# A change to a kernel

A Trainium2 kernel in raw Bass. Each change is traced through the code before it is run; then its result is given, and at the end why.

## The inputs

From the reference program:

~~~python
D_MODEL = 2048
BATCH = 1
SEQ = 256
DEPTH = 2
CTX_LEN = 256
GRID_W = 64
HEAD_DIM = 128
N_HEADS = (D_MODEL // 2) // HEAD_DIM
N_KV_HEADS = N_HEADS // 4
GQA_GROUP = N_HEADS // N_KV_HEADS
Q_WIDTH = N_HEADS * HEAD_DIM
KV_WIDTH = N_KV_HEADS * HEAD_DIM
N_FOURIER_GROUPS = 4
FOURIER_WIDTH = D_MODEL // 2
FOURIER_GROUP_DIM = FOURIER_WIDTH // N_FOURIER_GROUPS
EVEN_IN_WIDTH = FOURIER_WIDTH + Q_WIDTH + 2 * KV_WIDTH
EVEN_MIX_WIDTH = FOURIER_WIDTH + Q_WIDTH
WINDOW = 128
BLOCK = 128
ATTN_SCALE = HEAD_DIM ** -0.5
ROPE_THETA = 10000.0
ROPE_AXIS_DIM = HEAD_DIM // 2
CONV_WIDTH = 3
CONV_DIM = D_MODEL
D_FF = 4 * D_MODEL
N_MOD = 6
NORM_EPS = 1e-6
NEG_INF = -1e30
kernel_name = "hybrid_fourier_swa_shortconv_dit"
_drawn_inputs = setup_inputs
def setup_inputs(seed: int = 0) -> dict:
    key = jax.random.key(seed)
    ks = jax.random.split(key, 16)
    n_att = (DEPTH + 1) // 2
    n_conv = DEPTH // 2
    def nrm(k, shape, fan_in):
        return jax.random.normal(k, shape, jnp.float32) * fan_in ** -0.5
    return {
        "x": jax.random.normal(ks[0], (BATCH, SEQ, D_MODEL), jnp.float32),
        "c": jax.random.normal(ks[1], (BATCH, D_MODEL), jnp.float32),
        "ctx": jax.random.normal(ks[2], (BATCH, CTX_LEN, D_MODEL), jnp.float32),
        "c_ctx": jax.random.normal(ks[3], (D_MODEL,), jnp.float32),
        "w_mod": nrm(ks[4], (DEPTH, D_MODEL, N_MOD * D_MODEL), D_MODEL),
        "b_mod": 0.01 * jax.random.normal(ks[5], (DEPTH, N_MOD * D_MODEL), jnp.float32),
        "norm_gains": 1.0 + 0.01 * jax.random.normal(ks[6], (DEPTH, 4, D_MODEL), jnp.float32),
        "att_w_in": nrm(ks[7], (n_att, D_MODEL, EVEN_IN_WIDTH), D_MODEL),
        "att_sink": jax.random.normal(ks[8], (n_att, N_HEADS), jnp.float32),
        "att_w_out": nrm(ks[9], (n_att, EVEN_MIX_WIDTH, D_MODEL), EVEN_MIX_WIDTH),
        "conv_w_in": nrm(ks[10], (n_conv, D_MODEL, 3 * CONV_DIM), D_MODEL),
        "conv_w": nrm(ks[11], (n_conv, CONV_WIDTH, CONV_DIM), CONV_WIDTH),
        "conv_w_out": nrm(ks[12], (n_conv, CONV_DIM, D_MODEL), CONV_DIM),
        "mlp_w1": nrm(ks[13], (DEPTH, D_MODEL, D_FF), D_MODEL),
        "mlp_w2": nrm(ks[14], (DEPTH, D_FF, D_MODEL), D_FF),
    }
def setup_inputs(seed=0):
    import zlib
    import numpy as np
    out = dict(_drawn_inputs(seed))
    spreads = {}
    factors = {'b_mod': 2.704, 'norm_gains': 3.884, 'att_sink': 8.0}
    for name, (base, spread) in spreads.items():
        noise = np.random.default_rng([zlib.crc32(name.encode()), seed]).standard_normal(out[name].shape)
        drawn = base * np.exp(spread * noise) if base else spread * noise
        out[name] = __import__('jax').numpy.asarray(drawn.astype(out[name].dtype))
    for name, factor in factors.items():
        out[name] = (out[name] * factor).astype(out[name].dtype)
    return out
~~~

## The kernel

This version passes the check below. Parts that the changes do not touch are left out, as marked.

~~~python
from contextlib import ExitStack
import concourse.bass as bass
from concourse import mybir
F32 = mybir.dt.float32
F32R = mybir.dt.float32r
ALU = mybir.AluOpType
ACT = mybir.ActivationFunctionType
AX_X = mybir.AxisListType.X
RADD = bass.bass_isa.ReduceOp.add
P = 128
D = 2048
T = 256
KC = D // P
GW = 512
SLOTS = 4
CPS = 2
SL = KC // CPS
# ... lines 18 to 30 left out
ATT_COLS = (1024, 1536, 2048, 0, 512)
PG_MLP = (9, 57)
PG_CONV, PG_CO = 41, 53
W_KV, W_F = 2 * SL, 3 * SL
def slab_of(pg):
    return SL * pg
UNITS = [(0, 4, 0), (0, 4, 1), (0, 3, 0), (0, 2, 0), (0, 2, 1), (0, 3, 1), (0, 5, 0),
         (1, 0, 0), (1, 0, 1), (1, 1, 0), (1, 1, 1), (1, 2, 0), (0, 5, 1), (1, 2, 1),
# ... lines 39 to 44 stand in the diff
GATES = (3, 4, 6, 11, 12, 13, 18, 19)
U_WO, U_MLP0, U_CO, U_MLP1 = 5, 6, 17, 18
PAIRS = KC // 2
UNIT_AT = ((0,), (1,), (), (), (), (2,), (3,), ())
UNIT_EARLY = ((0, ((0,), (1,), (), (2,), (), (3,), (4,), ())), (5, ((0,), (1,), (), (2,), (), (3,), (4,), ())),
              (10, ((0,), (1,), (2,), (), (3,), (4,), (5,), ())), (16, ()))
def sums_before(pg):
    return 2 * pg - 1
def by_tokens(pg):
    return PG_F <= pg < PG_WO + 4 or PG_CO <= pg < PG_CO + 4 or any(
        pg0 <= pg < pg0 + 32 and (pg - pg0) % 8 >= 4 for pg0 in PG_MLP)
def copies_before(pg):
    return 2 * sum(1 for g in range(pg) if g != PG_KV and not by_tokens(g))
def halves_before(pg):
    return pg - (pg > PG_KV)
def pooled_before(un):
    if isinstance(un, int):
        return un - POOL_FIRST - sum(1 for c in COLUMN_UNITS if c < un)
    return un - (POOL_FIRST + 1)
def masks_before(un):
    return pooled_before(un) - sum(1 for g in GATES if POOL_FIRST <= g < un)
# ... lines 66 to 70 left out
def backbone_program(nc, x_in, c_in, ctx_in, c_ctx, w_mod, b_mod, gains, att_w_in, sink, att_w_out,
                     conv_w_in, conv_w, conv_w_out, mlp_w1, mlp_w2, tables, out):
    with ExitStack() as ctx:
        def sb(name, shape, dt=F32):
            return ctx.enter_context(nc.sbuf_tensor(name, shape, dt))
        def sem(name):
            return ctx.enter_context(nc.semaphore(name))
# ... lines 78 to 93 left out
        diag = sb("diag", [P, 4, P])
        st = sb("st", [P, 64])
        junk = sb("junk", [P, GW])
        small = sb("small", [P, 400])
        vt = sb("vt", [P, 12 * KC])
# ... lines 99 to 101 left out
        der = sb("der", [P, KC])
# ... lines 103 to 106 left out
        ps = ctx.enter_context(nc.psum_tensor("ps", [P, 8, 512], F32))
        ident, ones = tab[:, 0:128], tab[:, 128:256]
# ... lines 109 to 128 left out
        first_row = diag[:, 2, :]
        yt = yf.rearrange("p (a d) -> p a d", a=2)
        ucs = (tuple(yf[:, 1024 + GW * m:1024 + GW * (m + 1)] for m in range(2)),
# ... lines 132 to 135 left out
        sqj = [ff[:, 2048 + GW * i:2048 + GW * (i + 1)] for i in range(4)]
        mt = [fq[:, 8 + 2 * i:10 + 2 * i, :] for i in range(2)]
        yy, zz, xz = (st[:, 8 * i:8 * i + 8] for i in range(3))
        yy2, zz2, xz2 = (st[:, 24 + 2 * i:26 + 2 * i] for i in range(3))
        sd_y, r_y, sd_x, r_x, n_x, part, n_c, sd_c, r_c = (st[:, 30 + 2 * i:32 + 2 * i] for i in range(9))
# ... lines 141 to 145 left out
        tab_landed, small_landed, x_landed, ctx_landed = (sem(n) for n in (
            "tab_landed", "small_landed", "x_landed", "ctx_landed"))
        w_landed = [sem(f"w_landed{i}") for i in range(SLOTS)]
        start_landed = [sem(f"start_landed{i}") for i in range(START_SLOTS)]
        m_landed = [sem(f"m_landed{i}") for i in range(2)]
        mix_landed = [sem(f"mix_landed{i}") for i in range(SLOTS)]
        late_landed = [sem(f"late_landed{i}") for i in range(LATE_SLOTS)]
        late_used = sem("late_used")
        mix_used, mix_copied, first_row_ready, columns_done, gate_spread, gate_step = (sem(n) for n in (
            "mix_used", "mix_copied", "first_row_ready", "columns_done", "gate_spread", "gate_step"))
        hi_ready, lo_ready, slab_used, m_used = (sem(n) for n in ("hi_ready", "lo_ready", "slab_used", "m_used"))
        half_done, kv_copied, b_copied, sum_done = (sem(n) for n in (
            "half_done", "kv_copied", "b_copied", "sum_done"))
        small_t, small_copied, silu_exp, silu_step, crs_ready, crs_zero, start_used = (sem(n) for n in (
            "small_t", "small_copied", "silu_exp", "silu_step", "crs_ready", "crs_zero", "start_used"))
        sink_b, sink_copied = sem("sink_b"), sem("sink_copied")
        x_t, x_copied, ctx_t, ctx_copied = (sem(n) for n in ("x_t", "x_copied", "ctx_t", "ctx_copied"))
        row_copied, row_t, modc_step = (sem(n) for n in ("row_copied", "row_t", "modc_step"))
        acc_zeroed, unit_summed, unit_masked, unit_read, mod_ready = (sem(n) for n in (
            "acc_zeroed", "unit_summed", "unit_masked", "unit_read", "mod_ready"))
        sq_ready, sd_ready, rstd_ready, diag_ready, u_t = (sem(n) for n in (
# ... lines 167 to 172 stand in the diff
        rope_swapped, rope_step, rope_done = (sem(n) for n in ("rope_swapped", "rope_step", "rope_done"))
        v_ready = sem("v_ready")
        s_done, masked, max_ready, negm_ready, p_ready, den_ready, rden_ready, pn_ready = (sem(n) for n in (
            "s_done", "masked", "max_ready", "negm_ready", "p_ready", "den_ready", "rden_ready", "pn_ready"))
        pt_done, pt_copied, pv_done, o_hi, o_ready = (sem(n) for n in (
            "pt_done", "pt_copied", "pv_done", "o_hi", "o_ready"))
        fa_done, fa_copied, fb_done, fb_hi, f_ready = (sem(n) for n in (
            "fa_done", "fa_copied", "fb_done", "fb_hi", "f_ready"))
        relu2_ready, h_hi, h_ready = (sem(n) for n in ("relu2_ready", "h_hi", "h_ready"))
        z_edges, z_ready, conv_step = (sem(n) for n in ("z_edges", "z_ready", "conv_step"))
        cv_ready, v_hi, conv_ready = sem("cv_ready"), sem("v_hi"), sem("conv_ready")
        out_stored = sem("out_stored")
# ... lines 185 to 191 left out
        def modc_col(what, which):
            return modc[:, what, :].rearrange("p (c w) -> p c w", w=2)[:, :, which:which + 1]
        def left(slot, half):
            return ps[:, 4 * slot + 2 * half:4 * slot + 2 * half + 2, 0:T]
        def right(slot, half):
            return ps[:, 4 * slot + 2 * half:4 * slot + 2 * half + 2, T:2 * T]
        def two_tiles(bank):
# ... lines 199 to 204 stand in the diff
        @block.sync
        def _(sp):
            def rows(t):
                return t.rearrange("(c p) -> c p", p=P)
            stage = acc[:, 0, :]
            sp.dma_start(tab[:, 0:TAB_FIRST], tables[:, 0:TAB_FIRST]).then_inc(tab_landed, 16)
            sp.dma_start(stage[0:16, 0:128], rows(c_in.rearrange("a d -> (a d)"))).then_inc(small_landed, 16)
# ... lines 212 to 226 left out
            def w_slab(wt, row0, col0, s):
                return wt[bass.ds(row0 + s * CPS * P, CPS * P), bass.ds(col0, GW)].rearrange("(c p) n -> p c n", p=P)
            def load_unit_slab(m, slot, l, k, col0):
                if not (isinstance(m, int) and m < 2):
                    sp.wait_ge(m_used, m - 1)
                sp.dma_start(mraw[:, slot, :], w_mod[l, bass.ds(k * P, P), bass.ds(col0, HALF)]).then_inc(m_landed[slot], 16)
# ... lines 233 to 240 left out
            def stage_loads(w0, wt, row0, col0, un, n_m, l, mcol, ahead, early=False, gate_un=None):
                for i in range(4):
                    source = ahead if i == 3 else out_slab((i + 1) * GW) if wt is None else group_slabs(
                        wt, row0, col0 + (i + 1) * GW)
                    k0, at = UNIT_EARLY[i] if early else (4 * i, UNIT_AT)
                    load_step(w0 + SL * (i + 1), source, first_slab(un) + k0, k0, l, mcol, at if n_m else ())
                    if gate_un is not None and i == 0:
                        gate_rows(gate_un)
            for w in range(START_SLABS):
# ... lines 250 to 261 left out
                if w == LOAD_CTX:
                    sp.dma_start(yt, ctx_in[0].rearrange("(a p) d -> p a d", p=P)).then_inc(ctx_landed, 16)
            wi = att_w_in[0]
            mcol = lambda un: UNITS[un][1] * D + UNITS[un][2] * HALF
            def load_rows(j, half):
# ... lines 267 to 270 left out
                col = (2 + 3 * i) * D + c0
                sp.dma_start(bias_row,
                             b_mod[l, col:col + HALF].unsqueeze(0).broadcast_to([P, HALF])).then_inc(rows_landed, 16)
# ... lines 274 to 323 left out
            def mlp_loads(l, u0, loop_units, ahead):
                w1, w2 = mlp_w1[l], mlp_w2[l]
                w0 = slab_of(PG_MLP[l])
# ... lines 327 to 352 left out
            for a in range(2):
                for b in range(4):
                    sp.wait_ge(x_step, 24 + 4 * a + b + 1)
# ... lines 356 to 359 left out
        def _(pe):
# ... lines 361 to 367 left out
            def turn_pair(src, d0, b, bank, turned):
                for c in range(2):
                    for a in range(2):
                        k = 2 * b + c
                        last = pe.matmul(ps[:, bank, c * T + a * P:c * T + (a + 1) * P], src[:, a, k * P:(k + 1) * P],
                                         diag[:, d0 + a, :], start=True, stop=True)
                last.then_inc(turned, 1)
# ... lines 375 to 382 left out
            def beside_slab(w):
                if 0 <= w - PE_TURN_CTX < 8:
                    i = w - PE_TURN_CTX
                    if i == 0:
                        pe.wait_ge(diag_ready, 1)
# ... lines 388 to 390 left out
                if 0 <= w - PE_TURN_X < 8:
                    i = w - PE_TURN_X
                    if i == 0:
                        pe.wait_ge(diag_ready, 2)
# ... lines 395 to 400 left out
            def group_slab(pg, slot, src, s):
                for half in range(2):
                    for c in range(CPS):
                        k = s * CPS + c
                        for m in (2 * half, 2 * half + 1):
                            cols = slice(c * GW + m * P, c * GW + (m + 1) * P)
# ... lines 407 to 413 left out
            def first_group_slab(s):
                pe.wait_ge(lo_ready, s + 1)
                pe.wait_ge(u_ready, s + 1)
# ... lines 417 to 440 left out
            def group(pg, slot, src, slab_waits=None, ahead=None):
                w0 = slab_of(pg)
                for s in range(SL):
                    if ahead is not None:
                        ahead(s)
                    pe.wait_ge(lo_ready, w0 + (s + 1))
# ... lines 447 to 449 left out
            def token_group(pg, slot, src, slab_waits, closing=False, order=tuple(range(SL)), src2=None):
                w0 = slab_of(pg)
                def products(s, a):
                    for c in range(CPS):
                        k = order[s] * CPS + c
                        left_src = src2 if src2 is not None and k >= KC // 2 else src
                        high = left_src[:, k, a * P:(a + 1) * P]
                        low = left_src[:, k, T + a * P:T + (a + 1) * P]
                        cols = slice(c * GW, (c + 1) * GW)
                        o = ps[:, 4 * slot + a, :]
                        first, final = s == 0 and c == 0, s == SL - 1 and c == CPS - 1
# ... lines 461 to 464 left out
                def slab_waits_all(s):
                    pe.wait_ge(lo_ready, w0 + (s + 1))
# ... lines 467 to 482 left out
            def group_kv():
                for s in range(SL):
                    pe.wait_ge(lo_ready, W_KV + s + 1)
                    pe.wait_ge(c_ready, s // 2 + 1)
                    for c in range(CPS):
                        k = s * CPS + c
                        for i, src in enumerate((u, h)):
                            for m in range(2):
                                cols = slice(c * GW + m * P, c * GW + (m + 1) * P)
# ... lines 492 to 497 left out
                            for a in range(2):
                                cols = slice(c * GW + 2 * P, (c + 1) * GW)
                                o = ps[:, 2 + i, a * T:(a + 1) * T]
                                high = src[:, k, a * P:(a + 1) * P]
                                low = src[:, k, T + a * P:T + (a + 1) * P]
# ... lines 503 to 507 left out
            def as_u_comes(base):
                return lambda s: pe.wait_ge(u_ready, base + s + 1)
# ... lines 510 to 515 left out
            def fourier_slab(i):
# ... lines 517 to 520 left out
                for a in range(2):
                    o = ps[:, 4 + a, :]
                    for c in range(CPS):
                        k = i % SL * CPS + c
                        high = u[:, k, a * P:(a + 1) * P]
                        low = u[:, k, T + a * P:T + (a + 1) * P]
                        cols = slice(c * GW, (c + 1) * GW)
# ... lines 528 to 650 left out
            for i in range(4):
                if i >= 2:
                    pe.wait_ge(sum_done, sums_before(PG_WO + i - 1))
                token_group(PG_WO + i, (PG_WO + i) % 2, u,
                            (out_waits, None, None, lambda s: sum_columns(U_WO) if s == 4 else None)[i], closing=(i == 3),
                            order=OUT_ORDER, src2=h)
            def turns(j, slot):
# ... lines 658 to 681 stand in the diff
            def mlp_groups(l):
                pg0, n0 = PG_MLP[l], 32 * l
                def quarter(q, opened=False):
                    for i in range(4):
                        if not (opened and i == 0):
                            pe.wait_ge(sum_done, q * 16 + sums_before(pg0 + i - 1))
                        start = opened and i == 0
                        group(q * 8 + (pg0 + i), (pg0 + i) % 2, u, as_u_comes((8, 24)[l]) if start else None,
                              turns(2 * l, (pg0 + 1) % 2) if start else None)
                    for i in range(4):
                        pe.wait_ge(sum_done, q * 16 + sums_before(pg0 + 4 + i - 1))
                        token_group(q * 8 + (pg0 + 4 + i), (pg0 + i) % 2, h, lambda s: pe.wait_ge(h_ready, q * 8 + (n0 + s + 1)),
# ... lines 694 to 699 left out
            for i in range(12):
                if i:
                    pe.wait_ge(sum_done, sums_before(PG_CONV + i - 1))
                group(PG_CONV + i, (PG_CONV + i) % 2, u, None if i else as_u_comes(16),
                      None if i else turns(1, (PG_CONV + 1) % 2))
# ... lines 705 to 713 left out
        def _(act):
            def hi(w, s):
                act.wait_ge(w_landed[s], w * 4 + (16 - 4 * s))
                if not (isinstance(w, int) and w < SLOTS):
                    act.wait_ge(slab_used, w - (SLOTS - 1))
                act.activation(whi[:, s, :], raw[:, s, :], ACT.Copy).then_inc(hi_ready, 1)
            def step(w, evict=None, after=None, closing=False):
                for s in range(2 if closing else SL):
                    if s == 3 and evict:
                        evict()
                    hi(w + s, s % SLOTS)
# ... lines 725 to 732 left out
            act.activation(sg[:, :], cT, ACT.Exp, scale=-1.0).then_inc(silu_exp, 1)
            act.wait_ge(silu_step, 3)
            act.wait_ge(crs_zero, 1)
            act.activation(crs[:, :, 0:2], cs[:, :].rearrange("p (w k) -> p k w", w=2), ACT.Copy).then_inc(crs_ready, 1)
            def square_rows(n, src, total):
                act.activation(ff[:, n % 2 * D:(n % 2 + 1) * D], src, ACT.Square, accum_out=total).then_inc(sq_ready, 1)
            def root(dst, total):
                act.activation(dst, total, ACT.Sqrt, bias=eps, scale=1.0 / D).then_inc(sd_ready, 1)
            def copy_row(hv):
# ... lines 742 to 747 left out
                act.activation(row[hv % 2].rearrange("p (m n) -> p m n", m=2), ps[:, bank:bank + 2, :],
                               ACT.Copy).then_inc(row_copied, 1)
            act.wait_ge(ctx_landed, 16)
            for a in range(2):
                square_rows(a, yt[:, a, :], n_c[:, a:a + 1])
# ... lines 753 to 760 left out
            for i in range(8):
                act.wait_ge(ctx_t, i + 1)
                act.activation(fq[:, 2 * i:2 * i + 2, :], two_tiles(6 + i % 2), ACT.Copy).then_inc(ctx_copied, 1)
# ... lines 764 to 767 left out
            def pair_high(n, src):
                b = n % PAIRS
                act.wait_ge(u_shifted, n + 1)
                act.activation(u[:, 2 * b:2 * b + 2, 0:T], src, ACT.Copy).then_inc(u_hi, 1)
# ... lines 772 to 777 left out
            def context_high(b):
                act.wait_ge(modc_step, 4)
                act.wait_ge(ctx_copied, 8)
                for c in range(4 * b, 4 * b + 4):
                    last = act.activation(fq[:, c, :], fq[:, c, :], ACT.Identity, scale=modc_col(0, 1)[:, c],
                                          bias=modc_col(1, 1)[:, c])
                last.then_inc(c_shifted, 1)
                act.wait_ge(c_shifted, b + 1)
                act.activation(h[:, 4 * b:4 * b + 4, 0:T], fq[:, 4 * b:4 * b + 4, :], ACT.Copy).then_inc(c_hi, 1)
            def right_halves(pg, slot, step_q=0):
                for half in range(2):
                    if half == 0:
                        act.wait_ge(half_done, step_q * 8 + (halves_before(pg) + 1))
                    else:
                        act.wait_ge(slab_used, step_q * 64 + (slab_of(pg) + SL))
# ... lines 793 to 795 left out
                    act.activation(tmp[half][:, :, :], right(slot, half), ACT.Copy).then_inc(b_copied, 1)
# ... lines 797 to 819 left out
            act.activation(kT[:, :, T:2 * T], two_tiles(1), ACT.Copy).then_inc(kv_copied, 1)
            rope_swap(4)
            act.activation(sg[:, 0:1], sg[:, 0:1], ACT.Exp)
            for i in range(2):
                act.activation(v[:, 2 * i:2 * i + 2, :], two_tiles(2 + i), ACT.Copy).then_inc(v_ready, 1)
# ... lines 825 to 832 left out
            def normalized(un):
                act.wait_ge(p_ready, un + 1)
                act.wait_ge(rden_ready, un + 1)
                act.activation(prob[un % 2], prob[un % 2], ACT.Copy, scale=sm[:, 4, un:un + 1]).then_inc(pn_ready, 1)
            def probs_turned(un):
# ... lines 838 to 841 left out
                act.activation(probT[hd % 2][:, :, qt * P:(qt + 1) * P],
                               ps[:, 2, :].rearrange("p (k q) -> p k q", k=4), ACT.Copy).then_inc(pt_copied, 1)
            def token_transformed(g):
                if g >= 2:
                    act.wait_ge(fb_done, g - 1)
                for m in range(2):
                    act.wait_ge(fa_done, 2 * g + m + 1)
                    for trig, sign in ((0, 1.0), (1, -1.0)):
                        act.activation(ucs[g % 2][m][:, trig * T:(trig + 1) * T], ps[:, 4 + m, trig * T:(trig + 1) * T],
                                       ACT.Copy, scale=sign / T).then_inc(fa_copied, 1)
            def fourier_high(g):
                act.wait_ge(fb_done, g + 1)
                act.activation(u[:, 2 * g:2 * g + 2, 0:T], two_tiles(g % 2), ACT.Copy).then_inc(fb_hi, 1)
            def o_high(hd):
                act.wait_ge(pv_done, hd + 1)
                act.activation(h[:, 8 + hd, 0:T], ps[:, 3, (hd % 2) * T:(hd % 2 + 1) * T], ACT.Copy).then_inc(o_hi, 1)
            def copy_mix_row(i):
                act.wait_ge(mix_used, UNIT * (i + 1))
                act.activation(mix_row[i].rearrange("p (m n) -> p m n", m=2), ps[:, 6:8, :],
                               ACT.Copy).then_inc(mix_copied, 1)
            for t in range(25):
                if t in MIX_COPIES:
                    copy_mix_row(MIX_COPIES.index(t))
                if t <= 16:
                    hi(W_F + 3 + t, (3 + t) % SLOTS)
# ... lines 867 to 878 left out
            def take_rows(j, pg, i, rows=(0, 1)):
                for a in rows:
                    if a == 0:
                        act.wait_ge(half_done, halves_before(pg) + 1)
                    else:
                        act.wait_ge(slab_used, slab_of(pg) + SL)
# ... lines 885 to 887 left out
                    act.activation(whole[a], row_of(pg, a), ACT.Copy).then_inc(sum_done, 1)
            def row_squares(j, pg, i, rows=(0, 1)):
                for a in rows:
# ... lines 891 to 895 left out
                    if j < 3:
# ... lines 897 to 899 left out
                        act.activation(sqj[2 + a], yt[:, a, i * GW:(i + 1) * GW], ACT.Square,
                                       accum_out=zz[:, 4 * a + i:4 * a + i + 1]).then_inc(zsq_ready, 1)
            def row_norm(j, pg, a, w_ahead=None):
# ... lines 903 to 908 left out
                if w_ahead is not None and a == 0:
                    hi(w_ahead, 0)
                    hi(w_ahead + 1, 1)
            def out_stage(j, pg0, w_ahead):
                for i in range(4):
                    w = slab_of(pg0 + i + 1) if i < 3 else w_ahead
                    if i == 3:
                        for a in range(2):
                            take_rows(j, pg0 + i, i, (a,))
                            row_norm(j, pg0 + i, a, w)
                        break
                    for s in range(SL):
                        if s == 3:
                            take_rows(j, pg0 + i, i)
# ... lines 923 to 935 stand in the diff
                    def f():
                        for half in range(2):
                            act.wait_ge(relu2_ready, q * 8 + (n0 + 2 * i + half + 1))
                            act.activation(h[:, 4 * i + 2 * half:4 * i + 2 * half + 2, 0:T], relu2[half],
                                           ACT.Copy).then_inc(h_hi, 1)
                    return f
                def halves(q, i):
                    return lambda: right_halves(pg0 + i, (pg0 + i) % 2, q)
                def w1_steps(q):
                    for i in range(4):
                        step(q * 64 + slab_of(pg0 + i + 1), halves(q, i), h_high(q, i))
                def w2_steps(q):
                    for i in range(4):
                        step(q * 64 + slab_of(pg0 + i + 5))
# ... lines 950 to 955 left out
                for i in range(3):
                    for s in range(SL):
                        hi(slab_of(pg0 + 28 + i + 1) + s, s % SLOTS)
                        if s == 7:
                            row_squares(1 + 2 * l, pg0 + 28 + i, i)
                for a in range(2):
                    row_norm(1 + 2 * l, pg0 + 31, a, None if l else slab_of(PG_CONV))
# ... lines 963 to 971 stand in the diff
                        act.wait_ge(cv_ready, 2 * t + half + 1)
                        c = 4 * t + 2 * half
                        act.activation(h[:, c:c + 2, 0:T], cgc[:, 2 * half:2 * half + 2, :],
                                       ACT.Copy).then_inc(v_hi, 1)
                return f
            for t in range(4):
                w = slab_of(PG_CONV + 3 * t)
                for j in range(3):
# ... lines 980 to 986 stand in the diff
            def lo(w, s):
                dve.wait_ge(hi_ready, w + 1)
                dve.tensor_tensor(wlo[:, s, :], raw[:, s, :], whi[:, s, :], ALU.subtract).then_inc(lo_ready, 1)
            def unit_slab(m, parity, un, k, acc_i):
                src = mraw[:, parity, :]
                dve.wait_ge(m_landed[parity], m * 8 + (16 - 8 * parity))
                dve.wait_ge(acc_zeroed, un - (POOL_FIRST - 1))
# ... lines 994 to 996 left out
                dve.scalar_tensor_tensor(out=a, in0=src, scalar=cs[:, bass.ds(k, 1)], in1=a,
                                         op0=ALU.mult, op1=ALU.add).then_inc(m_used, 1)
            def first_unit_slab(m):
# ... lines 1000 to 1004 left out
                if k == 0:
                    dve.tensor_scalar(a, src, cs[:, k:k + 1], None, ALU.mult).then_inc(m_used, 1)
                else:
                    dve.scalar_tensor_tensor(out=a, in0=src, scalar=cs[:, k:k + 1], in1=a,
                                             op0=ALU.mult, op1=ALU.add).then_inc(m_used, 1)
            def late_unit_slab(k):
                src = early[:, k % LATE_SLOTS, :]
                dve.wait_ge(late_landed[k % LATE_SLOTS], 16 * (k // LATE_SLOTS + 1))
                if k == 0:
                    dve.wait_ge(mix_used, UNIT * len(MIX_UNITS))
                    dve.tensor_scalar(late_sum, src, cs[:, k:k + 1], None, ALU.mult).then_inc(late_used, 1)
                else:
                    dve.wait_ge(late_used, k)
                    dve.scalar_tensor_tensor(out=late_sum, in0=src, scalar=cs[:, k:k + 1], in1=late_sum,
                                             op0=ALU.mult, op1=ALU.add).then_inc(late_used, 1)
# ... lines 1020 to 1022 left out
            def step(w, units, take=None, after=None, closing=False):
                for s in range(2 if closing else SL):
                    if s == 3 and take:
                        take()
                    lo(w + s, s % SLOTS)
# ... lines 1028 to 1043 left out
            def finish_unit(un, col, masks=None):
# ... lines 1045 to 1047 left out
                dve.tensor_tensor(blocks, blocks, ident.unsqueeze(1).broadcast_to([P, KC // 2, P]),
                                  ALU.mult).then_inc(unit_masked, 1)
# ... lines 1050 to 1053 left out
                dve.tensor_tensor(vt[:, bass.ds(col, KC // 2)], t8[:, :], bT[:, bass.ds(col, KC // 2)],
                                  ALU.add).then_inc(mod_ready, 1)
            def finish_gate(un):
# ... lines 1057 to 1071 left out
                dve.tensor_tensor(g, g, b, ALU.mult).then_inc(mod_ready, 1)
            def finish(un):
                if un in COLUMN_UNITS:
                    dve.wait_ge(columns_done, 2 + COLUMN_UNITS.index(un))
                    dve.wait_ge(mod_ready, un)
                    col = unit_col(un)
                    dve.tensor_tensor(vt[:, col:col + KC // 2],
                                      ps[:, 6, 0:KC].rearrange("p (c w) -> p c w", w=2)[:, :, 0],
                                      bT[:, col:col + KC // 2], ALU.add).then_inc(mod_ready, 1)
# ... lines 1081 to 1089 left out
            dve.tensor_scalar(nsink[:, 1, :], ps[:, 2, 0:HEADS], -1.0, None, ALU.mult).then_inc(sink_copied, 1)
# ... lines 1091 to 1096 left out
            dve.tensor_tensor(cs[:, :], cT, sg[:, :], ALU.mult).then_inc(silu_step, 1)
            def reciprocal_root(n, dst, src):
                dve.wait_ge(sd_ready, n)
                dve.reciprocal(dst, src).then_inc(rstd_ready, 1)
                dve.wait_ge(rstd_ready, n)
            def diagonals(d0, r):
                dve.tensor_scalar(diag[:, d0, :], ident, r[:, 0:1], None, ALU.mult)
                dve.tensor_scalar(diag[:, d0 + 1, :], ident, r[:, 1:2], None, ALU.mult).then_inc(diag_ready, 1)
# ... lines 1105 to 1108 left out
            def mixer_vector(what, col, c0, n):
                turned = ps[:, 5 if what and not c0 else 4, 32 * what + 2 * c0:32 * what + 2 * (c0 + n)].rearrange("p (c r) -> p c r", r=2)
                bias = bT[:, col + c0:col + c0 + n].unsqueeze(2).broadcast_to([P, n, 2])
                dve.tensor_tensor(pairs(modc[:, what, 2 * c0:2 * (c0 + n)]), turned, bias, ALU.add).then_inc(modc_step, 1)
            def shift_pair(n, gs, shift, dst, src):
# ... lines 1114 to 1117 left out
                last.then_inc(u_shifted, 1)
            def pair_low(n, src):
                b = n % PAIRS
                dve.wait_ge(u_hi, n + 1)
                dve.tensor_tensor(u[:, 2 * b:2 * b + 2, T:2 * T], src, u[:, 2 * b:2 * b + 2, 0:T],
                                  ALU.subtract).then_inc(u_ready, 1)
# ... lines 1124 to 1126 left out
            def start_low(b):
                dve.wait_ge(u_shifted, b + 1)
# ... lines 1129 to 1133 left out
            for i in range(8):
                dve.wait_ge(x_t, i + 1)
                dve.tensor_copy(y[:, 2 * i:2 * i + 2, :], two_tiles(6 + i % 2)).then_inc(x_copied, 1)
# ... lines 1137 to 1139 left out
            dve.scalar_tensor_tensor(out=pairs(modc[:, 0, :]), in0=pairs(modc[:, 0, :]), scalar=1.0,
                                     in1=both(gT[:, 0:KC]), op0=ALU.add, op1=ALU.mult).then_inc(modc_step, 1)
# ... lines 1142 to 1166 left out
            def add_halves(pg, slot, half, dst):
                dve.wait_ge(b_copied, copies_before(pg) + half + 1)
                dve.tensor_tensor(dst, left(slot, half), tmp[half][:, :, :], ALU.add).then_inc(sum_done, 1)
            def rope(r, dst):
                dve.wait_ge(sum_done, 1 + r)
                dve.wait_ge(rope_swapped, r + 1)
                dve.tensor_tensor(qs[r % 2], qs[r % 2], cosT.unsqueeze(1).broadcast_to([P, 2, T]),
                                  ALU.mult).then_inc(rope_step, 1)
                dve.tensor_tensor(qsw[r % 2], qsw[r % 2], sinT.unsqueeze(1).broadcast_to([P, 2, T]),
                                  ALU.mult).then_inc(rope_step, 1)
# ... lines 1177 to 1194 left out
            dve.wait_ge(u_ready, 8)
# ... lines 1196 to 1203 left out
            dve.tensor_copy(qs[0], two_tiles(0)).then_inc(sum_done, 1)
            rope(4, kT[:, :, 0:T])
            dve.tensor_scalar(first_row, ones, sel[:, 0:1], None, ALU.mult).then_inc(first_row_ready, 1)
            def row_max(un):
# ... lines 1208 to 1214 left out
                dve.tensor_scalar(sm[:, 1, un:un + 1], sm[:, 0, un:un + 1], -SCALE, nsink[:, 1, hd:hd + 1],
                                  ALU.mult, ALU.min).then_inc(negm_ready, 1)
            def denominator(un):
                dve.wait_ge(p_ready, un + 1)
                col = slice(un, un + 1)
                dve.tensor_tensor(sm[:, 4, col], sm[:, 3, col], sm[:, 2, col], ALU.add).then_inc(den_ready, 1)
                dve.wait_ge(den_ready, un + 1)
                dve.reciprocal(sm[:, 4, col], sm[:, 4, col]).then_inc(rden_ready, 1)
# ... lines 1223 to 1230 left out
            def take_fourier(i):
                pg = PG_F + i
                for a in range(2):
                    if a == 0:
                        dve.wait_ge(half_done, halves_before(pg) + 1)
                    else:
                        dve.wait_ge(slab_used, slab_of(pg) + SL)
                    dve.tensor_copy(fin[:, a, i * GW:(i + 1) * GW], ps[:, 4 + a, :]).then_inc(sum_done, 1)
            def finish_first():
                dve.wait_ge(columns_done, 1)
                for un in range(3):
                    col = unit_col(un)
                    dve.tensor_tensor(vt[:, col:col + KC // 2],
                                      ps[:, 2, 16 * un:16 * un + 16].rearrange("p (c w) -> p c w", w=2)[:, :, 0],
                                      bT[:, col:col + KC // 2], ALU.add).then_inc(mod_ready, 1)
# ... lines 1246 to 1265 left out
            def take_row(pg, i, a):
                if a == 0:
                    dve.wait_ge(half_done, halves_before(pg) + 1)
                else:
                    dve.wait_ge(slab_used, slab_of(pg) + SL)
                dve.tensor_tensor(whole[a], row_of(pg, a), yt[:, a, i * GW:(i + 1) * GW], ALU.add).then_inc(sum_done, 1)
            def gate_row(j, pg, i, a):
                cols = slice(i * GW, (i + 1) * GW)
# ... lines 1274 to 1276 left out
                dve.tensor_tensor(yt[:, a, cols], whole[a], gate[j][:, cols], ALU.mult).then_inc(yg_ready, 1)
                if j < 3:
# ... lines 1279 to 1281 left out
                    dve.scalar_tensor_tensor(out=junk[:, :], in0=yt[:, a, cols], scalar=2.0, in1=x[:, a, cols],
                                             op0=ALU.mult, op1=ALU.mult,
                                             accum_out=xz[:, 4 * a + i:4 * a + i + 1]).then_inc(xz_ready, 1)
            def last_stage(j, pg0, units, w_ahead, y_before, finished=()):
# ... lines 1286 to 1293 left out
                for i in range(3):
                    for s in range(SL):
                        lo(slab_of(pg0 + i + 1) + s, s % SLOTS)
# ... lines 1297 to 1304 left out
                for a in range(2):
# ... lines 1306 to 1308 left out
                    if w_ahead is not None and a == 0:
                        lo(w_ahead, 0)
            def x_piece(j, g, a):
                cols = slice(g * GW, (g + 1) * GW)
                dve.scalar_tensor_tensor(out=x[:, a, cols], in0=yt[:, a, cols], scalar=r_y[:, a:a + 1],
                                         in1=x[:, a, cols], op0=ALU.mult, op1=ALU.add).then_inc(x_step, 1)
            def row_norm(j, a):
                col = slice(a, a + 1)
                n, r = 2 + 4 * j + (2 * a if j < 3 else a), r_y[:, col]
                dve.wait_ge(ysq_ready, 8 * j + a + 7)
                dve.tensor_reduce(yy2[:, col], yy[:, 4 * a:4 * a + 4], AX_X, ALU.add).then_inc(sums_ready, 1)
# ... lines 1320 to 1326 left out
                reciprocal_root(n + 1, r, sd_y[:, col])
                if j == 3:
                    for g in range(4):
                        x_piece(j, g, a)
                    return
                dve.wait_ge(n_sums, 2 * j + a + 1)
                dve.tensor_scalar(part[:, col], zz2[:, col], r, xz2[:, col], ALU.mult, ALU.add).then_inc(n_step, 1)
                dve.wait_ge(n_step, 4 * j + 2 * a + 1)
# ... lines 1335 to 1349 stand in the diff
                dve.wait_ge(gs_ready, j + 1)
                gs, sh = der[:, :].unsqueeze(2), vt[:, shift:shift + KC].unsqueeze(2)
                slot = (w0 // SL + 1) % 2
                n0 = 8 * (j + 1)
                def shifted(b):
                    dve.wait_ge(u_t, 8 * j + b + 1)
                    if b >= 2:
# ... lines 1357 to 1374 stand in the diff
                    def f():
                        for half in range(2):
                            n = q * 8 + (n0 + 2 * i + half)
                            dve.wait_ge(b_copied, q * 8 + (copies_before(pg0 + i) + half + 1))
                            dve.tensor_tensor(tsum[half], left((pg0 + i) % 2, half), tmp[half][:, :, :],
                                              ALU.add).then_inc(sum_done, 1)
                        for half in range(2):
                            n = q * 8 + (n0 + 2 * i + half)
# ... lines 1383 to 1385 left out
                            dve.scalar_tensor_tensor(out=relu2[half], in0=tsum[half], scalar=0.0, in1=tsum[half],
                                                     op0=ALU.max, op1=ALU.mult).then_inc(relu2_ready, 1)
                    return f
                def low_h(q, i):
                    def f():
                        for half in range(2):
                            n = q * 8 + (n0 + 2 * i + half)
# ... lines 1393 to 1398 left out
                def take_y(q, i, first=False):
                    def f():
                        pg = pg0 + 4 + i
                        cols = slice(i * GW, (i + 1) * GW)
                        for a in range(2):
                            if a == 0:
                                dve.wait_ge(half_done, q * 8 + (halves_before(pg) + 1))
                            else:
                                dve.wait_ge(slab_used, q * 64 + (slab_of(pg) + SL))
                            if first:
                                dve.tensor_copy(yt[:, a, cols], row_of(pg, a)).then_inc(sum_done, 1)
                            else:
                                dve.wait_ge(sum_done, q * 16 + (sums_before(pg) + a - 8))
                                dve.tensor_tensor(yt[:, a, cols], row_of(pg, a), yt[:, a, cols],
                                                  ALU.add).then_inc(sum_done, 1)
                    return f
                def w1_steps(q, un, n_m):
                    for i in range(4):
                        step(q * 64 + slab_of(pg0 + i + 1), stage_units(un, n_m, i, 0), take_h(q, i), low_h(q, i))
                def w2_steps(q, un, n_m, first=False):
                    for i in range(4):
                        step(q * 64 + slab_of(pg0 + i + 5), stage_units(un, n_m, i, 1), take_y(q, i, first))
# ... lines 1421 to 1423 left out
                with dve.Fori(1, 3) as q:
                    un, col = q * 2 + u0, q * KC + (unit_col(8) - KC)
                    w1_steps(q, un, loop_units)
                    if loop_units:
                        finish_unit(un - 1, col - 8, q * 2 + (masks_before(7) - 2))
                    w2_steps(q, un + 1, loop_units)
                    if loop_units:
                        finish_unit(un, col, q * 2 + (masks_before(8) - 2))
# ... lines 1432 to 1435 left out
                last_stage(1 + 2 * l, pg0 + 28, closing_units, slab_of(PG_CONV) if l == 0 else None, True,
                           ((), (u0 + 6,)) if loop_units else ())
            boundary(0, 4 * KC, 2 * KC, 3 * KC, slab_of(PG_MLP[0]))
            mlp(0, U_MLP0, 2)
            L1, G1 = 6 * KC, 4 * KC
            boundary(1, L1 + KC, G1, L1, slab_of(PG_CONV))
            dve.wait_ge(u_ready, 24)
# ... lines 1443 to 1445 left out
            def take_gc(t):
                def f():
                    for half in range(2):
                        pg = PG_CONV + 3 * t
                        add_halves(pg, pg % 2, half, cgc[:, 2 * half:2 * half + 2, :])
                return f
            def take_z(t):
                def f():
                    pg = PG_CONV + 3 * t + 1
                    for half in range(2):
                        add_halves(pg, pg % 2, half, cy[:, 2 * half:2 * half + 2, :])
                    for half in range(2):
                        dve.wait_ge(sum_done, sums_before(pg) + half + 1)
                        dve.tensor_tensor(zpad[:, 2 * half:2 * half + 2, 1:T + 1], cy[:, 2 * half:2 * half + 2, :],
                                          cgc[:, 2 * half:2 * half + 2, :], ALU.mult).then_inc(z_ready, 1)
                return f
            def convolve(t):
                def f():
                    dve.wait_ge(z_ready, 2 * t + 2)
                    for step_i, tap in enumerate((1, 0, 2)):
                        for m in range(4):
                            z = zpad[:, m, tap:tap + T]
                            col = tap * KC + 4 * t + m
# ... lines 1469 to 1477 left out
            def take_v(t):
                def f():
# ... lines 1480 to 1482 left out
                    for half in range(2):
                        dve.wait_ge(sum_done, sums_before(pg) + half + 1)
                        dve.tensor_tensor(cgc[:, 2 * half:2 * half + 2, :], cgc[:, 2 * half:2 * half + 2, :],
                                          cy[:, 2 * half:2 * half + 2, :], ALU.mult).then_inc(cv_ready, 1)
# ... lines 1487 to 1509 left out
        def _(pool):
# ... lines 1511 to 1513 left out
            for un in range(POOL_FIRST, len(UNITS)):
# ... lines 1515 to 1519 left out
                if un == 13:
                    pool.wait_ge(u_ready, 24)
# ... lines 1522 to 1583 left out
~~~

## The check

Each version is built for the chip and then run in the instruction-level simulator with its race detector on. The run must end, and the outputs must be finite and agree with the reference within bounds. A version can fail by a data race, a semaphore race, a deadlock, NaN or inf, wrong values, a read of memory that it has not written, or a refusal by the build. The simulator fills memory that was never written with NaN and refuses most reads of bytes that still belong to an earlier tile.

## Change 1, to the kernel above

~~~diff
--- before.py
+++ after.py
@@ -39,6 +39,7 @@
          (1, 3, 0), (1, 3, 1), (1, 4, 0), (1, 4, 1), (1, 5, 0), (1, 5, 1)]
 MIX_UNITS = (2, 3)
 LATE_UNIT, LATE_SLOTS = 4, 3
+ACT_PAIRS = (1, 3, 5)
 DVE_FIRST = 2
 POOL_FIRST = 5
 COLUMN_UNITS = (5, 17)
@@ -167,6 +168,7 @@
             "sq_ready", "sd_ready", "rstd_ready", "diag_ready", "u_t"))
         ysq_ready, yg_ready, zsq_ready, xz_ready, sums_ready, n_step, x_step = (sem(n) for n in (
             "ysq_ready", "yg_ready", "zsq_ready", "xz_ready", "sums_ready", "n_step", "x_step"))
+        first_scaled, x_scaled, act_shifted = sem("first_scaled"), sem("x_scaled"), sem("act_shifted")
         rows_landed, gs_ready, u_shifted, u_hi, u_ready, n_sums = (sem(n) for n in (
             "rows_landed", "gs_ready", "u_shifted", "u_hi", "u_ready", "n_sums"))
         c_shifted, c_hi, c_ready = (sem(n) for n in ("c_shifted", "c_hi", "c_ready"))
@@ -199,6 +201,8 @@
             return ps[:, bank, :].rearrange("p (c t) -> p c t", c=2)
         def row_of(pg, a):
             return ps[:, 4 * (pg % 2) + a, :]
+        def shifts_through(j, b):
+            return 8 + 5 * j + sum(1 for p in range(b + 1) if p not in ACT_PAIRS)
         def turn_bank(slot, b):
             return 4 * slot + (2 + b) % 4
         block = ctx.enter_context(nc.Block())
@@ -658,24 +662,30 @@
                 def turn_half(b, a):
                     for c in range(2):
                         k = 2 * b + c
-                        last = pe.matmul(ps[:, turn_bank(slot, b), c * T + a * P:c * T + (a + 1) * P],
-                                         x[:, a, k * P:(k + 1) * P], diag[:, a, :], start=True, stop=True)
+                        last = pe.transpose(ps[:, turn_bank(slot, b), c * T + a * P:c * T + (a + 1) * P],
+                                            yt[:, a, k * P:(k + 1) * P], ident)
                     if a:
                         last.then_inc(u_t, 1)
                 def turn(b):
                     if b % 2 == 0:
-                        pe.wait_ge(x_step, 8 * j + b + 2)
-                    if b >= 4:
-                        pe.wait_ge(u_shifted, 8 * (j + 1) + b - 3)
-                    turn_pair(x, 0, b, turn_bank(slot, b), u_t)
+                        pe.wait_ge(x_scaled, 6 * j + b)
+                    if b in (5, 7):
+                        pe.wait_ge(act_shifted, 3 * j + (b - 3) // 2)
+                    elif b >= 4:
+                        pe.wait_ge(u_shifted, shifts_through(j, b - 4))
+                    turn_half(b, 0)
+                    turn_half(b, 1)
                 def ahead(s):
                     if s == 0:
-                        for a in range(2):
-                            pe.wait_ge(diag_ready, 3 + 2 * j + a)
-                            pe.wait_ge(x_step, 8 * j + a + 1)
-                            turn_half(0, a)
-                            turn_half(1, a)
+                        pe.wait_ge(first_scaled, 3 * j + 1)
+                        turn_half(0, 0)
+                        turn_half(1, 0)
+                        for b in range(2):
+                            pe.wait_ge(first_scaled, 3 * j + 2 + b)
+                            turn_half(b, 1)
+                    elif s == 1:
                         turn(2)
+                        turn(3)
                     elif s < SL - 2:
                         turn(s + 2)
                 return ahead
@@ -923,13 +933,46 @@
                         hi(w + s, s % SLOTS)
                         if s == 7:
                             row_squares(j, pg0 + i, i)
-            def boundary(j, w0):
+            def boundary(j, w0, shift):
+                slot = (w0 // SL + 1) % 2
+                def shifted(b):
+                    act.wait_ge(u_t, 8 * j + b + 1)
+                    if b >= 2:
+                        act.wait_ge(u_ready, 8 * (j + 1) + b - 1)
+                    for c in range(2):
+                        k = 2 * b + c
+                        last = act.activation(mt[b % 2][:, c, :], two_tiles(turn_bank(slot, b))[:, c, :], ACT.Identity,
+                                              scale=der[:, k:k + 1], bias=vt[:, shift + k:shift + k + 1])
+                    last.then_inc(act_shifted, 1)
+                def high(b):
+                    if b in ACT_PAIRS:
+                        act.wait_ge(act_shifted, 3 * j + (b + 1) // 2)
+                    else:
+                        act.wait_ge(u_shifted, shifts_through(j, b))
+                    act.activation(u[:, 2 * b:2 * b + 2, 0:T], mt[b % 2], ACT.Copy).then_inc(u_hi, 1)
+                def scale_x(g):
+                    for a in range(2):
+                        cols = slice(g * GW, (g + 1) * GW)
+                        act.wait_ge(rstd_ready, 4 + 4 * j + 2 * a)
+                        act.wait_ge(x_step, 8 * j + 2 * g + a + 1)
+                        act.activation(yt[:, a, cols], x[:, a, cols], ACT.Copy, scale=r_x[:, a:a + 1]
+                                       ).then_inc(x_scaled, 1)
+                act.wait_ge(gs_ready, j + 1)
+                high(0)
+                shifted(1)
+                high(1)
+                scale_x(1)
                 hi(w0 + 2, 2)
                 hi(w0 + 3, 3)
-                for b in range(PAIRS):
-                    pair_high(8 * (j + 1) + b, mt[b % 2])
-                    if 2 <= b < 6:
-                        hi(w0 + 2 + b, (2 + b) % SLOTS)
+                for b in (2, 4):
+                    high(b)
+                    shifted(b + 1)
+                    scale_x(b // 2 + 1)
+                    hi(w0 + b + 2, (b + 2) % SLOTS)
+                    high(b + 1)
+                    hi(w0 + b + 3, (b + 3) % SLOTS)
+                high(6)
+                high(7)
             def mlp(l):
                 pg0, n0 = PG_MLP[l], 32 * l
                 def h_high(q, i):
@@ -963,9 +1006,9 @@
             for s in range(SLOTS, SL):
                 hi(slab_of(PG_WO) + s, s % SLOTS)
             out_stage(0, PG_WO, slab_of(PG_MLP[0]))
-            boundary(0, slab_of(PG_MLP[0]))
+            boundary(0, slab_of(PG_MLP[0]), 3 * KC)
             mlp(0)
-            boundary(1, slab_of(PG_CONV))
+            boundary(1, slab_of(PG_CONV), 6 * KC)
             def v_high(t):
                 def f():
                     for half in range(2):
@@ -980,7 +1023,7 @@
                     step(w + (j + 1) * SL, lambda: right_halves(PG_CONV + 3 * t + j, (PG_CONV + 3 * t + j) % 2),
                          v_high(t) if j == 2 else None)
             out_stage(2, PG_CO, slab_of(PG_MLP[1]))
-            boundary(2, slab_of(PG_MLP[1]))
+            boundary(2, slab_of(PG_MLP[1]), 9 * KC)
             mlp(1)
         @block.vector
         def _(dve):
@@ -1335,15 +1378,16 @@
                 dve.tensor_scalar(n_x[:, col], part[:, col], r, n_x[:, col], ALU.mult, ALU.add).then_inc(n_step, 1)
                 x_piece(j, 0, a)
                 reciprocal_root(n + 2, r_x[:, col], sd_x[:, col])
-                dve.tensor_scalar(diag[:, a, :], ident, r_x[:, col], None, ALU.mult).then_inc(diag_ready, 1)
+                dve.wait_ge(x_step, 8 * j + a + 1)
+                for first, wide in ((0, GW),) if a == 0 else ((0, T), (T, T)):
+                    dve.tensor_scalar(yt[:, a, first:first + wide], x[:, a, first:first + wide], r_x[:, col], None,
+                                      ALU.mult).then_inc(first_scaled, 1)
             for s in range(SLOTS, SL):
                 lo(slab_of(PG_WO) + s, s % SLOTS)
             def out_units(un):
                 return lambda i: stage_units(un, 4, i, un % 2, True)
             last_stage(0, PG_WO, out_units(U_WO), slab_of(PG_MLP[0]), False, ((3,), (4,), (), (5,)))
             def boundary(j, scale, gain, shift, w0):
-                for a in range(2):
-                    x_piece(j, 1, a)
                 dve.wait_ge(mod_ready, MOD_NEEDED[j])
                 dve.scalar_tensor_tensor(out=der[:, :], in0=vt[:, scale:scale + KC], scalar=1.0,
                                          in1=gT[:, gain:gain + KC], op0=ALU.add, op1=ALU.mult).then_inc(gs_ready, 1)
@@ -1357,18 +1401,24 @@
                         dve.wait_ge(u_ready, n0 + b - 1)
                     shift_pair(n0 + b, gs, sh, mt[b % 2], two_tiles(turn_bank(slot, b)))
                 def low(b):
-                    dve.wait_ge(u_shifted, n0 + b + 1)
+                    if b in ACT_PAIRS:
+                        dve.wait_ge(act_shifted, 3 * j + (b + 1) // 2)
+                    else:
+                        dve.wait_ge(u_shifted, shifts_through(j, b))
                     pair_low(n0 + b, mt[b % 2])
-                shifted(0)
-                for b in range(PAIRS):
-                    if b + 1 < PAIRS:
-                        shifted(b + 1)
+                for b in range(0, PAIRS, 2):
+                    shifted(b)
+                    if b < 6:
+                        x_piece(j, b // 2 + 1, 0)
                     low(b)
-                    if b < 7:
-                        lo(w0 + 1 + b, (1 + b) % SLOTS)
-                    if b in (1, 3):
-                        for a in range(2):
-                            x_piece(j, b // 2 + 2, a)
+                    if b:
+                        lo(w0 + b, b % SLOTS)
+                    if b < 6:
+                        x_piece(j, b // 2 + 1, 1)
+                    else:
+                        shifted(7)
+                    low(b + 1)
+                    lo(w0 + b + 1, (b + 1) % SLOTS)
             def mlp(l, u0, loop_units):
                 pg0, n0 = PG_MLP[l], 32 * l
                 def take_h(q, i):
~~~

### Trace

1. Hunks in order.
- `ACT_PAIRS = (1, 3, 5)`; new semaphores `first_scaled`, `x_scaled`, `act_shifted`; helper `shifts_through`.
- PE `turns`: transposes of `yt` against `ident` replace products of `x` with `diag[:, a, :]`. Waits move to the new semaphores, except `u_shifted` for pairs 4 and 6, and `turn(2)` joins `turn(3)` at s=1.
- Act `boundary`: takes `shift`, shifts pairs 1, 3, 5 from PSUM into `mt[1]`, makes all highs, and scales `x` into `yt` for pieces 1..3.
- Act calls pass `3 * KC`, `6 * KC`, `9 * KC`.
- DVE `row_norm`: the `diag` write becomes scaled writes of `yt` piece 0.
- DVE `boundary`: shifts 0, 2, 4, 6, 7, all lows, with the `x_piece` calls spread out.

2. Counts of `u_shifted`. Start gives 8, as the old wait `8 * (j + 1) + b - 3` implies. Each boundary now adds five. For j=0, `shifts_through` gives b=0: 9, b=2: 10, b=4: 11, b=6: 12, b=7: 13. j=1 starts from 13 and its b=0 is 14; j=2 starts from 18. DVE issues 0, 2, 4, 6, 7 in that order, so the values match. `act_shifted` gets 3j+1, 3j+2, 3j+3 for pairs 1, 3, 5, and `(b + 1) // 2` gives 1, 2, 3.

3. Counts of `first_scaled`. Row a=0 makes one write of 512 columns (3j+1); row a=1 makes two of 256 (3j+2, 3j+3). PE waits 3j+1, then turns a=0 of pairs 0 and 1, which read columns 0:512. It then waits 3j+2 and 3j+3 for columns 0:256 and 256:512 of a=1. Stage j=3 returns before these writes. `u_t` rises only under `if a`, in pair order 0, 1.

4. Counts of `x_scaled`. Each `scale_x(g)` adds two, so g=1, 2, 3 reach 6j+2, 6j+4, 6j+6. PE waits `6 * j + b` at b=2, 4, 6, and pair b lies in piece b//2. Odd pairs 3, 5, 7 share the piece of the pair before.

5. Can Act scale a piece before DVE is done with it? `x_piece(j, g, a)` reads `yt` and writes `x`. Its `x_step` value is 8j+2g+a+1: g=0 in `row_norm` gives 8j+1 and 8j+2, and g=1 gives 8j+3 and 8j+4 in the new order too. Act waits exactly that. `r_x` is guarded by `rstd_ready` 4+4j+2a, equal to n+2 for n=2+4j+2a. Both RAW and WAR are closed.

6. Could Act still be reading `yt` for squares when DVE overwrites piece 0? Part of the sum code (1320 to 1326) is left out, but `r_x` is computed from `zz2`, and `n_sums` is waited on before `part`. The squares of that row must have landed for that value. Act's own scalings wait `rstd_ready` for that same `r_x`, so they follow its squares too.

7. PSUM banks. `slab_of(pg) // SL` is pg, so for pg 9, 41 and 57 Act's slot is 0, the same as PE's `(pg0 + 1) % 2`. Pairs 0..7 use banks 2, 3, 0, 1, 2, 3, 0, 1, while the running group holds banks 4..7. Reuse:
- pair 4 (bank 2) waits `shifts_through(j, 0)`;
- pair 5 (bank 3) waits `act_shifted` 3j+1, pair 1's read;
- pair 6 (bank 0) waits `shifts_through(j, 2)`;
- pair 7 (bank 1) waits 3j+2, pair 3's read.
Pairs 2 and 3 overwrite the rows of the preceding token group. Both rows were evicted before `r_x` of a=1 existed, and `first_scaled` 3j+3 comes after that. No two engines meet in one bank.

8. `mt` buffers. `mt[0]` is written by DVE for b=0, 2, 4, 6, each from b=2 on waiting `u_ready` n0+b-1, the low of b-2. That low itself waited for `u_hi`, so both readers are done. `mt[1]` is written by Act for 1, 3, 5 and by DVE for 7. Act waits 8(j+1)+2 at b=3 and +4 at b=5; DVE waits n0+6 at b=7. The first write, pair 1, follows `gs_ready`, incremented by DVE after its earlier uses of that memory. Closed by `act.wait_ge(gs_ready, j + 1)`.

9. New Act reads `der` and `vt`. `der` is written by the instruction that increments `gs_ready`. `vt[shift]` is written by DVE before it, behind the `mod_ready` wait. Offsets: DVE uses 3·KC and L1=6·KC for j=0 and 1. DVE's third call is left out; the layout by layer puts layer 1's MLP shift at 6·KC+3·KC = 9·KC. The next `der` write follows DVE's wait for `act_shifted` of pair 5.

10. Deadlock walk, first trips.
- PE turns 0 and 1. DVE `shifted(0)`, `x_piece(1,0)`, then `low(0)` waits for Act `high(0)`, which needs only `shifted(0)`.
- Act `shifted(1)` and `high(1)`, then `scale_x(1)` needs 8j+4 from `x_piece(1,1)`. DVE issues that before `low(1)`, right after `low(0)`. It proceeds.
- PE slab 0 needs `lo_ready` w0+1 (DVE's `lo(w_ahead, 0)`) and `u_ready` 8(j+1)+1. At s=1 it turns 2 and 3 after `x_scaled` 6j+2.
- Act `hi(w0+3)` needs `slab_used` w0: the previous group is finished.

11. Middle trip, b=2. DVE `shifted(2)`, `x_piece(2,0)`, `low(2)` after Act `high(2)`, `lo(w0+2)`, `x_piece(2,1)`. Act `shifted(3)` needs `u_t` 8j+4, present, and `u_ready` +2, present. `scale_x(2)` needs 8j+6, issued before `low(3)`. `hi(w0+4)` needs `slab_used` w0+1, slab 0. `high(3)` then frees `low(3)`. `hi(w0+5)` needs slab 1, whose operands `lo(w0+1)` and `low(1)` are done.

12. Last trips. At b=4, Act `shifted(5)` needs `turn(5)` at s=3, after slab 2, with `lo(w0+2)` and `low(2)` done. `scale_x(3)` needs 8j+8, issued before `low(5)`. `hi(w0+7)` needs slab 3, whose `lo(w0+3)` and `low(3)` are done. `turn(6)` runs at s=4; `turn(7)` at s=5 follows slab 4, which needs `lo(w0+4)` and `low(4)`, both before `shifted(7)`. The chain ends with `lo(w0+7)`. `u_hi` rises in pair order 0..7, as `pair_low` expects. No cycle.

13. `yt` lives longer now. Its next MLP write is `take_y`, behind `half_done` of a later PE group. TensorE matmuls complete in order, as the Trainium skill's TensorE page states, so the transposes are over. In the conv layer the visible restarts wait `u_ready` 24, which comes after every turn. Whether a left-out line reuses `yf` on `x_step` cannot be seen.

14. Legality. `yt` in SBUF with fp32 `ident` goes to fp32 PSUM, 128x128 each. The Trainium skill's PSUM page says transposes write the input dtype uncast. Each output is a disjoint block with nothing accumulated, so cleared bits in the bank do no harm. A `[P, 1]` scale with `ACT.Copy` already appears in `normalized`. Identity with scale and bias columns appears in `context_high`.

15. Values: (x·r_x) transposed, then scale and shift, is the same quantity as x times the diagonal. The old `diag_ready` waits 3 and up went away with their increments; waits 1 and 2 remain fed by `diagonals`.

16. Weighing: no fault found. The riskiest new access is Act's overwrite of `yt` pieces and PE's read of them, closed by `act.wait_ge(x_step, 8 * j + 2 * g + a + 1)` and `pe.wait_ge(x_scaled, 6 * j + b)`. What remains is left-out aliasing of `yf`. The forecast is a pass.

Verdict before the run: it passes the check (chance of passing: 87 in 100).

### Result

The version passed the check. It also gave the right result on a Trainium2 chip.

## Why change 1 passed

A near version failed with a data race:

~~~text
PsumBankConflict: PSUM bank conflict (core 0): Activation READ(ps) and the earlier DVE READ(ps) both use PSUM bank 2, partitions 0-31, and nothing orders them: the earlier instruction is DVE instruction #351 and engine Activation is only synchronized with DVE instructions through #349.
[cut]
~~~

From that version to this one (the hunks that bear on the fault; one other is left out):

~~~diff
--- before.py
+++ after.py
@@ -40,4 +40,5 @@
 MIX_UNITS = (2, 3)
 LATE_UNIT, LATE_SLOTS = 4, 3
+ACT_PAIRS = (1, 3, 5)
 DVE_FIRST = 2
 POOL_FIRST = 5
@@ -201,4 +202,6 @@
         def row_of(pg, a):
             return ps[:, 4 * (pg % 2) + a, :]
+        def shifts_through(j, b):
+            return 8 + 5 * j + sum(1 for p in range(b + 1) if p not in ACT_PAIRS)
         def turn_bank(slot, b):
             return 4 * slot + (2 + b) % 4
@@ -667,7 +670,8 @@
                     if b % 2 == 0:
                         pe.wait_ge(x_scaled, 6 * j + b)
-                    if b >= 4:
-                        pe.wait_ge(u_shifted, 8 * (j + 1) + b - 3)
-                        pe.wait_ge(u_hi, 8 * (j + 1) + b - 3)
+                    if b in (5, 7):
+                        pe.wait_ge(act_shifted, 3 * j + (b - 3) // 2)
+                    elif b >= 4:
+                        pe.wait_ge(u_shifted, shifts_through(j, b - 4))
                     turn_half(b, 0)
                     turn_half(b, 1)
@@ -932,11 +936,19 @@
             def boundary(j, w0, shift):
                 slot = (w0 // SL + 1) % 2
-                def turned_high(b):
+                def shifted(b):
                     act.wait_ge(u_t, 8 * j + b + 1)
+                    if b >= 2:
+                        act.wait_ge(u_ready, 8 * (j + 1) + b - 1)
                     for c in range(2):
                         k = 2 * b + c
-                        last = act.activation(u[:, k, 0:T], two_tiles(turn_bank(slot, b))[:, c, :], ACT.Identity,
+                        last = act.activation(mt[b % 2][:, c, :], two_tiles(turn_bank(slot, b))[:, c, :], ACT.Identity,
                                               scale=der[:, k:k + 1], bias=vt[:, shift + k:shift + k + 1])
-                    last.then_inc(u_hi, 1)
+                    last.then_inc(act_shifted, 1)
+                def high(b):
+                    if b in ACT_PAIRS:
+                        act.wait_ge(act_shifted, 3 * j + (b + 1) // 2)
+                    else:
+                        act.wait_ge(u_shifted, shifts_through(j, b))
+                    act.activation(u[:, 2 * b:2 * b + 2, 0:T], mt[b % 2], ACT.Copy).then_inc(u_hi, 1)
                 def scale_x(g):
                     for a in range(2):
@@ -947,10 +959,19 @@
                                        ).then_inc(x_scaled, 1)
                 act.wait_ge(gs_ready, j + 1)
-                for b in range(PAIRS):
-                    turned_high(b)
-                    if b < 6:
-                        hi(w0 + 2 + b, (2 + b) % SLOTS)
-                    if b in (1, 2, 4):
-                        scale_x((1, 2, 2, 3, 3)[b])
+                high(0)
+                shifted(1)
+                high(1)
+                scale_x(1)
+                hi(w0 + 2, 2)
+                hi(w0 + 3, 3)
+                for b in (2, 4):
+                    high(b)
+                    shifted(b + 1)
+                    scale_x(b // 2 + 1)
+                    hi(w0 + b + 2, (b + 2) % SLOTS)
+                    high(b + 1)
+                    hi(w0 + b + 3, (b + 3) % SLOTS)
+                high(6)
+                high(7)
             def mlp(l):
                 pg0, n0 = PG_MLP[l], 32 * l
@@ -1381,17 +1402,22 @@
                     shift_pair(n0 + b, gs, sh, mt[b % 2], two_tiles(turn_bank(slot, b)))
                 def low(b):
-                    dve.wait_ge(u_shifted, n0 + b + 1)
+                    if b in ACT_PAIRS:
+                        dve.wait_ge(act_shifted, 3 * j + (b + 1) // 2)
+                    else:
+                        dve.wait_ge(u_shifted, shifts_through(j, b))
                     pair_low(n0 + b, mt[b % 2])
-                shifted(0)
-                low(0)
-                shifted(1)
-                for b in range(1, PAIRS):
-                    if b in (1, 2, 4):
-                        for a in range(2):
-                            x_piece(j, (1, 2, 2, 3, 3)[b], a)
+                for b in range(0, PAIRS, 2):
+                    shifted(b)
+                    if b < 6:
+                        x_piece(j, b // 2 + 1, 0)
                     low(b)
-                    lo(w0 + b, b % SLOTS)
-                    if b + 1 < PAIRS:
-                        shifted(b + 1)
+                    if b:
+                        lo(w0 + b, b % SLOTS)
+                    if b < 6:
+                        x_piece(j, b // 2 + 1, 1)
+                    else:
+                        shifted(7)
+                    low(b + 1)
+                    lo(w0 + b + 1, (b + 1) % SLOTS)
             def mlp(l, u0, loop_units):
                 pg0, n0 = PG_MLP[l], 32 * l
~~~

The easiest break is in PSUM, because Act now takes part in reading the turned pairs. In the near version `turned_high(b)` waited only on `u_t`, then read `two_tiles(turn_bank(slot, b))`. DVE's shift read the same bank after the same turn. Nothing ordered the two reads, and the message names them: Activation READ and DVE READ of bank 2. That is pair 0, the first to turn in bank 2 when the slot is 0: DVE's shift of it is two instructions, #350 and #351, right after the `gs_ready` one. The PE waits on both `u_shifted` and `u_hi` protected only the reuse of a bank.

Here each turned pair has one PSUM reader. DVE shifts 0, 2, 4, 6 and 7 and Act shifts 1, 3 and 5, each into `mt`. The other engine takes the pair from SBUF: `high(b)` waits `act.wait_ge(u_shifted, shifts_through(j, b))` and reads `mt[b % 2]`. Bank 1 changes reader, from Act (pair 3) to DVE (pair 7). `turn(7)` waits `act_shifted` at 3j+2 before rewriting it, and DVE then waits `u_t`.

The rule is in the message and in the Trainium skill's PSUM page: two engines may not use one bank and quadrant at once, reads included.

The trace in hindsight. The forecast was right. Step 7 decided it: it assigned the eight turns to banks 2, 3, 0, 1, 2, 3, 0, 1 and tied each reuse to the one reader's semaphore. Step 8 closed the `mt` handoff. Step 16 ranked the `yt` overwrite as riskiest, while the near version's run broke on the shared bank.

Steps 6, 9 and 13 leaned on left-out lines: the sum code, DVE's third boundary call, and the aliasing of `yf`. The pass shows no fault there under the simulator's detector. The separate chip run gave the right result.

To carry over. When work on PSUM data is split between ScalarE and VectorE, list every reader of each bank by engine, reads against reads included, and find the semaphore between any two. A wait that guards only the rewrite of the bank does not order its readers.
